# A change to a kernel

A Trainium2 kernel in raw Bass. Each change is traced through the code before it is run; then its result is given, and at the end why.

## The inputs

From the reference program:

~~~python
D_MODEL = 2048
BATCH = 1
SEQ = 256
DEPTH = 2
MIX_WIDTH = D_MODEL
SWA_WIDTH = MIX_WIDTH // 2
DN_WIDTH = MIX_WIDTH - SWA_WIDTH
HEAD_DIM = 64
N_Q_HEADS = SWA_WIDTH // HEAD_DIM
KV_GROUP = 8
N_KV_HEADS = N_Q_HEADS // KV_GROUP
WINDOW = 128
BLOCK = 128
ROPE_THETA = 10000.0
DN_HEAD_DIM = 128
DN_HEADS = DN_WIDTH // DN_HEAD_DIM
CONV_WIDTH = 4
CHUNK = 64
N_EXPERTS = 16
N_GROUPS = 4
EXPERTS_PER_GROUP = N_EXPERTS // N_GROUPS
TOP_K = 2
D_EXPERT = D_MODEL // 4
ALPHA = (2 * DEPTH) ** 0.25
BETA_INIT = (8 * DEPTH) ** -0.25
LN_EPS = 1e-5
RMS_EPS = 1e-6
SWA_KV_DIM = N_KV_HEADS * HEAD_DIM
DN_QKV_DIM = 3 * DN_WIDTH
PROJ_SIZES = (SWA_WIDTH, SWA_KV_DIM, SWA_KV_DIM, DN_QKV_DIM, DN_WIDTH, DN_HEADS, DN_HEADS)
PROJ_DIM = sum(PROJ_SIZES)
kernel_name = "hymba_swa_sink_gdn_grouped_moe_deepnorm"
_drawn_inputs = setup_inputs
def setup_inputs(seed: int = 0) -> dict:
    key = jax.random.key(seed)
    ks = jax.random.split(key, 20)
    f32 = jnp.float32
    def nrm(k, shape, scale):
        return jax.random.normal(k, shape, f32) * scale
    x = nrm(ks[0], (BATCH, SEQ, D_MODEL), 1.0)
    positions = jnp.broadcast_to(jnp.arange(SEQ, dtype=jnp.int32), (BATCH, SEQ))
    w_in = nrm(ks[1], (DEPTH, D_MODEL, PROJ_DIM), D_MODEL ** -0.5)
    attn_sinks = nrm(ks[2], (DEPTH, N_Q_HEADS), 0.5)
    conv_w = nrm(ks[3], (DEPTH, CONV_WIDTH, DN_QKV_DIM), CONV_WIDTH ** -0.5)
    a_log = jnp.log(jax.random.uniform(ks[4], (DEPTH, DN_HEADS), f32, 1.0, 16.0))
    dt = jnp.exp(jax.random.uniform(ks[5], (DEPTH, DN_HEADS), f32, math.log(1e-3), math.log(1e-1)))
    dt_bias = dt + jnp.log(-jnp.expm1(-dt))
    dn_norm_w = 1.0 + nrm(ks[6], (DEPTH, DN_HEAD_DIM), 0.02)
    w_out = nrm(ks[7], (DEPTH, MIX_WIDTH, D_MODEL), MIX_WIDTH ** -0.5 * BETA_INIT)
    ln1_g = 1.0 + nrm(ks[8], (DEPTH, D_MODEL), 0.02)
    ln1_b = nrm(ks[9], (DEPTH, D_MODEL), 0.02)
    router_w = nrm(ks[10], (D_MODEL, N_EXPERTS), D_MODEL ** -0.5)
    router_bias = nrm(ks[11], (N_EXPERTS,), 0.01)
    w_gate = nrm(ks[12], (DEPTH, N_EXPERTS, D_MODEL, D_EXPERT), D_MODEL ** -0.5)
    w_up = nrm(ks[13], (DEPTH, N_EXPERTS, D_MODEL, D_EXPERT), D_MODEL ** -0.5)
    w_down = nrm(ks[14], (DEPTH, N_EXPERTS, D_EXPERT, D_MODEL), D_EXPERT ** -0.5 * BETA_INIT)
    ln2_g = 1.0 + nrm(ks[15], (DEPTH, D_MODEL), 0.02)
    ln2_b = nrm(ks[16], (DEPTH, D_MODEL), 0.02)
    return {"x": x, "positions": positions, "w_in": w_in, "attn_sinks": attn_sinks,
            "conv_w": conv_w, "a_log": a_log, "dt_bias": dt_bias, "dn_norm_w": dn_norm_w,
            "w_out": w_out, "ln1_g": ln1_g, "ln1_b": ln1_b, "router_w": router_w,
            "router_bias": router_bias, "w_gate": w_gate, "w_up": w_up, "w_down": w_down,
            "ln2_g": ln2_g, "ln2_b": ln2_b}
def setup_inputs(seed=0):
    import zlib
    import numpy as np
    out = dict(_drawn_inputs(seed))
    spreads = {}
    factors = {'attn_sinks': 4.108, 'dn_norm_w': 3.969}
    for name, (base, spread) in spreads.items():
        noise = np.random.default_rng([zlib.crc32(name.encode()), seed]).standard_normal(out[name].shape)
        drawn = base * np.exp(spread * noise) if base else spread * noise
        out[name] = jnp.asarray(drawn.astype(out[name].dtype))
    for name, factor in factors.items():
        out[name] = (out[name] * factor).astype(out[name].dtype)
    return out
~~~

## The kernel

This version passes the check below. Parts that the changes do not touch are left out, as marked.

~~~python
from contextlib import ExitStack
import numpy as np
import concourse.bass as bass
from concourse import mybir
F32 = mybir.dt.float32
F32R = mybir.dt.float32r
I32 = mybir.dt.int32
ACT = mybir.ActivationFunctionType
ALU = mybir.AluOpType
AX = mybir.AxisListType
P = 128
WINDOW = 128
HEAD_DIM = 64
ROPE_THETA = 10000.0
# ... lines 15 to 17 left out
SLOTS = 64
# ... lines 19 to 22 left out
        self.sem, self.per = sem, per
    def at(self, turn, n):
        return turn * self.per + n
# ... lines 26 to 28 left out
    def do(self, ins):
        self.n += 1
        return ins.then_inc(self.counted.sem, 1)
    def sync(self):
        self.eng.wait_ge(self.counted.sem, self.counted.at(self.turn, self.n))
    def link(self, ins):
        self.do(ins)
        self.sync()
# ... lines 37 to 39 left out
def bc(ap, axis, n):
    ap = ap.unsqueeze(axis)
    shape = list(ap.shape)
    shape[axis] = n
    return ap.to_broadcast(shape)
def trunk(nc, x_in, positions, w_in, attn_sinks, conv_w, a_log, dt_bias, dn_norm_w, w_out, ln1_g, ln1_b,
          router_w, router_bias, w_gate, w_up, w_down, ln2_g, ln2_b, out):
    depth, D, proj_dim = w_in.shape
    T = x_in.shape[1]
    NT = T // P
    KC = D // P
# ... lines 51 to 57 left out
    n_exp = router_w.shape[1]
# ... lines 59 to 61 left out
    EXTRA = 2 * T // SLOTS
    TURNS = n_exp + EXTRA
    ALPHA = float((2 * depth) ** 0.25)
    HALF = n_dn // 2
    PANEL = 512
# ... lines 67 to 72 left out
    IN_PANELS = [("q", 0), ("q", PANEL), ("kv", off_kv)]
    IN_PANELS += [("dn", off_dn + which * dn_dim + half * PANEL) for half in range(2) for which in range(3)]
    IN_PANELS += [("z", off_z), ("z", off_z + PANEL)]
    N_IN = len(IN_PANELS)
    N_OUT = D // PANEL
    MIX_PIECES = 4 * (N_IN + N_OUT)
    ORDER = [(i, j) for i in range(N_IN) for j in range(4)]
    ORDER += [(i, j) for i in (N_IN, N_IN + 1) for j in range(3)] + [(N_IN, 3), (N_IN + 1, 3)]
    ORDER += [(i, j) for i in (N_IN + 2, N_IN + 3) for j in range(4)]
    assert len(ORDER) == MIX_PIECES
    EXP_PIECES = 12
    assert MIX_PIECES % RING == 0 and EXP_PIECES == 2 * RING
    MIX_USES = MIX_PIECES // RING
    LEVELS = P.bit_length() - 1
    N_FLAGS = 3 * n_exp
    ctx = ExitStack()
    with ctx:
        def sb(name, shape, dt=F32):
            return ctx.enter_context(nc.sbuf_tensor(name, shape, dt))
        def signal(name, per):
            return Signal(ctx.enter_context(nc.semaphore(name)), per)
        ring = sb("ring", [P, RING, PIECE])
        x_nat = sb("x_nat", [P, NT, D])
        x_t = sb("x_t", [P, KC * T])
        xT = x_t[:, :].rearrange("p (c t) -> p c t", c=KC)
        mix_acc = sb("mix_acc", [P, KC * T])
        mixT = mix_acc[:, :].rearrange("p (c t) -> p c t", c=KC)
        acc = mix_acc[:, :].rearrange("p (t d) -> p t d", t=NT)
        region_a = sb("region_a", [P, 7168])
# ... lines 102 to 106 left out
        gate_part = region_a[:, 0:512]
# ... lines 108 to 110 left out
        pick = region_a[:, 1536:1792].rearrange("p (t s) -> p t s", t=NT)
        y_hi = nc.alloc_sbuf_tensor_at("y_hi", [P, D], F32R, offset=region_a_at + 4 * 1792)
        y_lo = nc.alloc_sbuf_tensor_at("y_lo", [P, D], F32R, offset=region_a_at + 4 * (1792 + D))
        scat_rows = nc.alloc_sbuf_tensor_at("scat_rows", [P, NT * P], F32R,
                                            offset=region_a_at + 4 * (1792 + 2 * D))
# ... lines 116 to 126 left out
        ln_par = region_cd[:, 0:2 * D].rearrange("p (g d) -> p g d", g=2)
        slot_gate = sb("slot_gate", [P, 1])
        gate_col = sb("gate_col", [P, NT])
# ... lines 130 to 138 left out
        prob_t = sb("prob_t", [P, 4, 3 * P])
# ... lines 140 to 148 left out
        ident = sb("ident", [P, P])
# ... lines 150 to 154 left out
        slot_id = sb("slot_id", [P, P])
        fold = sb("fold", [P, SLOTS])
        before = sb("before", [P, EPG, EPG])
# ... lines 158 to 161 left out
        inv_freq = sb("inv_freq", [P, HEAD_DIM // 2])
        cos_t = sb("cos_t", [P, NT, HEAD_DIM // 2])
        sin_t = sb("sin_t", [P, NT, HEAD_DIM // 2])
# ... lines 165 to 170 stand in the diff
        w_ab = sb("w_ab", [P, KC, 2 * n_dn])
# ... lines 172 to 186 left out
        stats = sb("stats", [P, NT, D // PANEL, 6])
        mean_var = sb("mean_var", [P, NT, 2])
        ln_s = sb("ln_s", [P, 3, NT])
        r = sb("r", [P, 10, NT, n_exp])
        cmp_a = sb("cmp_a", [P, NT * N_GROUPS, EPG, EPG])
        cmp_b = sb("cmp_b", [P, NT * N_GROUPS, EPG, EPG])
# ... lines 193 to 199 stand in the diff
        ext = sb("ext", [P, 3, EXTRA])
        slot_of = sb("slot_of", [P, NT, TURNS])
        gate_of = sb("gate_of", [P, NT, TURNS])
        turns_f = sb("turns_f", [P, depth + 1])
        turns = sb("turns", [P, depth + 1], I32)
# ... lines 205 to 207 left out
        bank = [ctx.enter_context(nc.psum_tensor(f"bank{i}", [P, PANEL], F32)) for i in range(8)]
# ... lines 209 to 227 stand in the diff
        ab_done = signal("ab_done", 1)
# ... lines 229 to 275 left out
        rms_sqrt = signal("rms_sqrt", 4)
# ... lines 277 to 286 stand in the diff
        member_ready = signal("member_ready", 1)
# ... lines 288 to 296 stand in the diff
        gateup_done = signal("gateup_done", 2)
        gate_read = signal("gate_read", 1)
        up_read = signal("up_read", 1)
        scat_put = signal("scat_put", 8)
        scat_added = signal("scat_added", 8)
        scat_ready = signal("scat_ready", 1)
# ... lines 303 to 307 left out
        y_ready = signal("y_ready", 4)
# ... lines 309 to 314 left out
        def piece(n):
            return ring[:, n % RING, :].rearrange("p (k n) -> p k n", k=4)
# ... lines 317 to 321 left out
        def _(pool):
            s = Steps(pool, pool_steps, 0)
# ... lines 324 to 331 stand in the diff
            s.do(pool.memset(win_mask[:, :], -1e30))
# ... lines 333 to 348 stand in the diff
            select(fold[:, :], ALU.not_equal, 1.0, -SLOTS, [[-1, SLOTS]])
# ... lines 350 to 371 left out
            s.link(pool.iota(iota_i[:, :], pattern=[[0, 2], [1, SLOTS]], base=0, channel_multiplier=0))
# ... lines 373 to 382 stand in the diff
            def load(n, first, src):
                sp.wait_ge(ring_free.sem, first + (n + 1 if n < RING else n + 1 + RING))
                dst = piece(n)
                if src.shape[-1] != PANEL:
                    dst = dst[:, :, 0:src.shape[-1]]
                sp.dma_start(dst, src).then_inc(landed[n % RING].sem, 16)
            def expert(first, le, l=None):
                for j in range(EXP_PIECES):
                    if l is None or j >= RING:
                        sp.wait_ge(ring_free.sem, first + (j + 1))
# ... lines 393 to 406 left out
            with sp.Fori(0, depth) as l:
# ... lines 408 to 411 left out
                for n, (i, j) in enumerate(ORDER):
# ... lines 413 to 417 left out
                    else:
                        c0 = (i - N_IN) * PANEL
# ... lines 420 to 426 stand in the diff
                            .then_inc(small_loaded.sem, 16)
                        for dst, src in ((sinks, attn_sinks), (a_log_b, a_log), (dt_b, dt_bias), (dn_w, dn_norm_w)):
                            sp.dma_start(dst[:, :], row(src)).then_inc(small_loaded.sem, 16)
                    if (i, j) == (N_IN + 2, 0):
                        sp.wait_ge(to_done.sem, to_done.at(l, 4))
                        sp.dma_start(ln_par[:, 0, :], row(ln1_g)).then_inc(ln1_loaded.sem, 16)
# ... lines 433 to 439 stand in the diff
                    expert(first_e + e * EXP_PIECES, l * n_exp + e)
                sp.wait_ge(route_ready.sem, l + 1)
                sp.sem_inc(route_seen.sem, 1)
                more = sp.value_load(extra_n[0:1, bass.ds(l, 1)], min_val=0, max_val=EXTRA)
                with sp.If(more > 0):
# ... lines 445 to 452 stand in the diff
        def _(pe):
            pe.wait_ge(consts.sem, 1)
            def transposes(g, src, dst):
# ... lines 456 to 473 stand in the diff
                def k_step(i, k):
                    kind = IN_PANELS[i][0] if i < N_IN else "out"
                    j, kk = k // 4, k % 4
                    n = ORDER.index((i, j))
                    if k == 0:
                        if 2 <= i <= 10:
                            pe.wait_ge(proj_read.sem, proj_read.at(l, i - 1))
                        if i in (11, 12):
                            pe.wait_ge(z_read.sem, z_read.at(l, i - 10))
                        if i > 12:
                            pe.wait_ge(proj_read.sem, proj_read.at(l, i - 3))
                    if i in (11, 12) and k in (8, 12):
                        pe.wait_ge(to_read.sem, to_read.at(l, k // 2 - 2))
                    if kk == 0:
                        arrived(n, uses)
# ... lines 489 to 497 stand in the diff
                        for c in range(4):
# ... lines 499 to 504 left out
                            if k == KC - 1 and c == 1:
                                m.then_inc(proj_done.sem, 1)
                    else:
                        lhs = mixT if kind == "out" else xT
                        for t in range(NT):
# ... lines 510 to 513 left out
                            if k == KC - 1 and t == 0:
                                m.then_inc(proj_done.sem, 1)
# ... lines 516 to 529 stand in the diff
                for t in range(NT):
# ... lines 531 to 710 left out
                    turn_out(half)
# ... lines 712 to 723 stand in the diff
                m.then_inc(logit_done.sem, 1)
# ... lines 725 to 728 left out
                pe.matmul(bank[5][:, n_exp:2 * n_exp], ones[:, :], member[:, 0, :], start=False, stop=True)
# ... lines 730 to 737 stand in the diff
                            pe.wait_ge(scat_added.sem, added)
# ... lines 739 to 745 left out
                def scatter(i, last=False):
                    for n in range(8):
# ... lines 748 to 750 left out
                        if n >= 6:
                            pe.wait_ge(scat_added.sem, scat_added.at(i + l, n - 5))
                        pe.matmul(bank[SCAT_BANKS[n]][:, :], scat[:, t, :], y_hi[:, c * PANEL:(c + 1) * PANEL],
                                  start=True, stop=False)
                        pe.matmul(bank[SCAT_BANKS[n]][:, :], scat[:, t, :], y_lo[:, c * PANEL:(c + 1) * PANEL],
# ... lines 756 to 761 stand in the diff
# ... lines 762 to 768 left out
                    for w in range(2):
                        for j in range(4):
                            n = 4 * w + j
                            here(n)
                            for kk in range(4):
                                k = 4 * j + kk
                                side = k % 2
# ... lines 776 to 796 left out
                    for pair in range(2):
                        for c in range(4):
                            for side in range(2):
# ... lines 800 to 805 left out
                                if pair == 1 and c == side == 0:
                                    m.then_inc(ring_free.sem, 2)
                            if pair == 1:
                                m.then_inc(down_done.sem, 1)
                pe.wait_ge(scat_ready.sem, turns1 + (l + 1))
                pe.wait_ge(y_ready.sem, (turns1 + (l + 1)) * 4)
                pe.wait_ge(gather_read.sem, (turns1 + l) * 2 + 2)
                scatter(turns1, last=True)
        @block.scalar
        def _(act):
            act.wait_ge(consts.sem, 1)
            act.wait_ge(rope_dve.sem, 1)
# ... lines 818 to 833 stand in the diff
                act.activation(gates[:, 8], gates[:, 9], ACT.Exp, scale=-1.0).then_inc(ab_act.sem, 1)
# ... lines 835 to 906 left out
                for half in range(2):
# ... lines 908 to 930 left out
                    for t in range(NT):
                        act.wait_ge(to_done.sem, to_done.at(l, 2 * half + t + 1))
                        c = q_dim // P + half * HALF
# ... lines 934 to 965 stand in the diff
                    act.wait_ge(scat_put.sem, scat_put.at(i + l, 8))
                    act.activation(slot_gate[:, :], bank[0][:, NT * P:NT * P + 1], ACT.Copy)
                    act.activation(scat_rows[:, :], bank[0][:, 0:NT * P], ACT.Copy).then_inc(scat_ready.sem, 1)
# ... lines 969 to 971 left out
                    for c in range(4):
                        act.wait_ge(down_done.sem, i * 4 + (c + 1))
                        if c == 0:
# ... lines 975 to 988 stand in the diff
            big = 1.5 * 2.0 ** 23
            parts = (6.28125, 1.93500518798828125e-3, 3.0199159819e-07)
            for j, shift in ((1, 0.0), (2, 0.25)):
                s.link(ts(ang[:, 3], ang[:, 0], 1.0 / (2.0 * np.pi), shift, ALU.mult, ALU.add))
                s.link(ts(ang[:, 3], ang[:, 3], big, -big, ALU.add, ALU.add))
                src = ang[:, 0]
                for part in parts:
                    s.link(stt(out=ang[:, j], in0=ang[:, 3], scalar=-part, in1=src, op0=ALU.mult, op1=ALU.add))
                    src = ang[:, j]
                if j == 2:
                    s.link(ts(ang[:, j], ang[:, j], float(np.pi / 2), None, ALU.add))
                s.link(ts(ang[:, j], ang[:, j], SIN_LIMIT, -SIN_LIMIT, ALU.min, ALU.max))
# ... lines 1001 to 1017 stand in the diff
                    a = rot_a[:, 0:n].rearrange("p (h d) -> p h d", h=2 * heads)
                    b = rot_b[:, 0:n].rearrange("p (h d) -> p h d", h=2 * heads)
                    src = ps.rearrange("p (h d) -> p h d", h=2 * heads)
# ... lines 1021 to 1155 left out
                for half in range(2):
# ... lines 1157 to 1209 left out
                    for t in range(NT):
# ... lines 1211 to 1213 left out
                        dve.tensor_reduce(rms[:, 0], sq, AX.X, ALU.add).then_inc(rms_arg.sem, 1)
                        dve.wait_ge(rms_sqrt.sem, rms_sqrt.at(l, n + 1))
                        s.link(dve.reciprocal(rms[:, 2], rms[:, 1]))
                        s.link(tt(o[:, t], o[:, t], bc(rms[:, 2], 2, P), ALU.mult))
# ... lines 1218 to 1256 stand in the diff
                s.link(ts(r[:, 0], r[:, 0], 1.0, None, ALU.add))
# ... lines 1258 to 1284 left out
                slot1 = r[:, 7]
# ... lines 1286 to 1291 stand in the diff
                s.sync()
                s.link(dve.tensor_copy(cum[:, 0, :], flags[:, :]))
                side, step = 0, 1
                while step < N_FLAGS:
                    s.do(dve.tensor_copy(cum[:, 1 - side, 0:step], cum[:, side, 0:step]))
                    s.link(tt(cum[:, 1 - side, step:], cum[:, side, step:], cum[:, side, 0:N_FLAGS - step], ALU.add))
                    side, step = 1 - side, 2 * step
# ... lines 1299 to 1305 left out
                s.do(dve.tensor_copy(extra_n[:, bass.ds(l, 1)], cum[:, side, N_FLAGS - 1:N_FLAGS]))
# ... lines 1307 to 1314 stand in the diff
                    s.link(dve.tensor_reduce(slot_of[:, t, n_exp:], h1, AX.X, ALU.add))
# ... lines 1316 to 1318 left out
                    s.link(ts(slot_of[:, t, n_exp:], slot_of[:, t, n_exp:], -1.0, None, ALU.add))
# ... lines 1320 to 1348 stand in the diff
                    dve.tensor_copy(up_part, bank[3][:, :]).then_inc(up_read.sem, 1)
                    pick_tokens(turn + 1).then_inc(pick_ready.sem, 1)
# ... lines 1351 to 1355 left out
                    for c in range(4):
                        dve.wait_ge(hi_ready.sem, i * 4 + (c + 1))
# ... lines 1358 to 1368 stand in the diff
def kernel(**inputs):
# ... lines 1370 to 1384 left out
~~~

## The check

Each version is built for the chip and then run in the instruction-level simulator with its race detector on. The run must end, and the outputs must be finite and agree with the reference within bounds. A version can fail by a data race, a semaphore race, a deadlock, NaN or inf, wrong values, a read of memory that it has not written, or a refusal by the build. The simulator fills memory that was never written with NaN and refuses most reads of bytes that still belong to an earlier tile.

## Change 1, to the kernel above

~~~diff
--- before.py
+++ after.py
@@ -165,6 +165,7 @@
         ang = sb("ang", [P, 4, NT, HEAD_DIM // 2])
         pos_i = sb("pos_i", [P, NT], I32)
         pos_f = sb("pos_f", [P, NT])
+        zero = sb("zero", [P, 1])
         eps_dn = sb("eps_dn", [P, 3])
         w_rout = sb("w_rout", [P, KC, n_exp])
         b_rout = sb("b_rout", [P, n_exp])
@@ -193,7 +194,7 @@
         gr = sb("gr", [P, 3, NT, N_GROUPS])
         cum = sb("cum", [P, 2, N_FLAGS])
         flags = sb("flags", [P, N_FLAGS])
-        route_tmp = prob_t[:, :, :].rearrange("p a c -> p (a c)")[:, 0:2 * EXTRA * N_FLAGS + EXTRA * n_exp]
+        route_tmp = region_a[:, 0:2 * EXTRA * N_FLAGS + EXTRA * n_exp]
         hot = route_tmp[:, 0:EXTRA * N_FLAGS].rearrange("p (j i) -> p j i", j=EXTRA)
         hot_w = route_tmp[:, EXTRA * N_FLAGS:2 * EXTRA * N_FLAGS].rearrange("p (j i) -> p j i", j=EXTRA)
         hot_e = route_tmp[:, 2 * EXTRA * N_FLAGS:].rearrange("p (j e) -> p j e", j=EXTRA)
@@ -209,19 +210,20 @@
         consts = signal("consts", 0)
         pool_steps = signal("pool_steps", 0)
         once_loaded = signal("once_loaded", 0)
+        pos_loaded = signal("pos_loaded", 0)
         rope_act = signal("rope_act", 0)
         rope_dve = signal("rope_dve", 0)
         dve_setup = signal("dve_setup", 0)
         ring_free = signal("ring_free", 0)
         landed = [signal(f"landed{i}", 0) for i in range(2 * RING)]
-        layer_open = signal("layer_open", 1)
+        layer_open = signal("layer_open", 4)
         small_loaded = signal("small_loaded", 96)
         taps_done = signal("taps_done", 1)
         ln1_loaded = signal("ln1_loaded", 32)
         ln2_loaded = signal("ln2_loaded", 32)
         xt_done = signal("xt_done", 16)
-        xt_act = signal("xt_act", 8)
-        xt_dve = signal("xt_dve", 8)
+        xt_act = signal("xt_act", 10)
+        xt_dve = signal("xt_dve", 6)
         proj_done = signal("proj_done", 2 * (N_IN + N_OUT))
         proj_read = signal("proj_read", N_IN + N_OUT - 2)
         z_read = signal("z_read", 2)
@@ -277,10 +279,9 @@
         dn_out = signal("dn_out", 4)
         to_done = signal("to_done", 4)
         to_read = signal("to_read", 4)
-        res_ready = signal("res_ready", 2)
+        var_ready = signal("var_ready", 4)
         ln_sqrt = signal("ln_sqrt", 4)
-        ln_fac = signal("ln_fac", 4)
-        ln_norm = signal("ln_norm", 4)
+        acc_ready = signal("acc_ready", 1)
         ln_done = signal("ln_done", 4)
         logit_done = signal("logit_done", 1)
         logit_exp = signal("logit_exp", 1)
@@ -288,9 +289,10 @@
         rank_done = signal("rank_done", 1)
         route_ready = signal("route_ready", 1)
         route_seen = signal("route_seen", 1)
+        open_seen = signal("open_seen", 1)
         moe_open = signal("moe_open", 1)
         act_steps = signal("act_steps", 5)
-        dve_steps = signal("dve_steps", 348)
+        dve_steps = signal("dve_steps", 345)
         gather_done = signal("gather_done", 2)
         gather_read = signal("gather_read", 2)
         pick_ready = signal("pick_ready", 1)
@@ -324,8 +326,15 @@
             def select(ap, op, fill, base, pattern):
                 s.link(pool.affine_select(out=ap, in_=ap, compare_op=op, fill=fill, base=base,
                                           pattern=pattern, channel_multiplier=1))
+            s.do(pool.memset(ident[:, :], 0.0))
+            s.do(pool.memset(turns[:, :], 0))
+            for i in range(HEAD_DIM // 2):
+                f = np.float32(1.0) / np.power(np.float32(ROPE_THETA), np.float32(2 * i / HEAD_DIM))
+                s.do(pool.memset(inv_freq[:, i:i + 1], float(f)))
+            s.sync()
+            select(ident[:, :], ALU.not_equal, 1.0, 0, [[-1, P]])
+            pool.sem_inc(consts.sem, 1)
             s.do(pool.memset(ones[:, :], 1.0))
-            s.do(pool.memset(ident[:, :], 0.0))
             s.do(pool.memset(tri[:, :], 0.0))
             s.do(pool.memset(tri_strict[:, :], 0.0))
             s.do(pool.memset(level_mask[:, :, :], 0.0))
@@ -333,16 +342,12 @@
             s.do(pool.memset(fold[:, :], 0.0))
             s.do(pool.memset(before[:, :, :], 0.0))
             s.do(pool.memset(flag_off[:, :], 0.0))
-            s.do(pool.memset(turns[:, :], 0))
             s.do(pool.memset(turns_f[:, :], 0.0))
+            s.do(pool.memset(zero[:, :], 0.0))
             s.do(pool.memset(eps_dn[:, 0:1], float(dk * RMS_EPS)))
             s.do(pool.memset(eps_dn[:, 1:2], RMS_EPS))
             s.do(pool.memset(eps_dn[:, 2:3], LN_EPS))
-            for i in range(HEAD_DIM // 2):
-                f = np.float32(1.0) / np.power(np.float32(ROPE_THETA), np.float32(2 * i / HEAD_DIM))
-                s.do(pool.memset(inv_freq[:, i:i + 1], float(f)))
             s.sync()
-            select(ident[:, :], ALU.not_equal, 1.0, 0, [[-1, P]])
             select(tri[:, :], ALU.is_gt, 1.0, 0, [[-1, P]])
             select(tri_strict[:, :], ALU.is_ge, 1.0, 0, [[-1, P]])
             select(fold[:, :], ALU.not_equal, 1.0, 0, [[-1, SLOTS]])
@@ -373,10 +378,10 @@
             pool.tensor_copy(slot_id[:, :], iota_i[:, :]).then_inc(consts.sem, 1)
         @block.sync
         def _(sp):
+            with nc.allow_non_contiguous_dma(reason="256 positions, one for each token's partition"):
+                sp.dma_start(pos_i[:, :], positions.rearrange("b (t p) -> p (b t)", p=P)).then_inc(pos_loaded.sem, 16)
             for t in range(NT):
                 sp.dma_start(x_nat[:, t, :], x_in[0, t * P:(t + 1) * P, :]).then_inc(once_loaded.sem, 16)
-            with nc.allow_non_contiguous_dma(reason="256 positions, one for each token's partition"):
-                sp.dma_start(pos_i[:, :], positions.rearrange("b (t p) -> p (b t)", p=P)).then_inc(once_loaded.sem, 16)
             sp.dma_start(w_rout[:, :, :], router_w.rearrange("(k p) e -> p k e", p=P)).then_inc(once_loaded.sem, 16)
             sp.dma_start(b_rout[:, :], router_bias.partition_broadcast(P)).then_inc(once_loaded.sem, 16)
             sp.wait_ge(consts.sem, 1)
@@ -420,7 +425,8 @@
                         load(n, first, w_out_v[bass.ds(l, 1), :, 4 * j:4 * j + 4, c0:c0 + PANEL]
                              .rearrange("a p k n -> (a p) k n"))
                     if (i, j) == (0, 3):
-                        sp.wait_ge(layer_open.sem, l + 1)
+                        sp.wait_ge(layer_open.sem, layer_open.at(l, 4))
+                        sp.sem_inc(open_seen.sem, 1)
                         sp.dma_start(w_ab[:, :, :], w_in_v[bass.ds(l, 1), :, :, off_ab:off_ab + 2 * n_dn]
                                      .rearrange("a p k n -> (a p) k n")).then_inc(small_loaded.sem, 16)
                         sp.dma_start(taps_nat[:, :], conv_w[bass.ds(l, 1)].rearrange("a w (c p) -> (a w c) p", p=P))\
@@ -433,7 +439,7 @@
                         sp.dma_start(ln_par[:, 1, :], row(ln1_b)).then_inc(ln1_loaded.sem, 16)
                 first_e = sp.snap(l * MIX_PIECES + turns0 * EXP_PIECES + MIX_PIECES)
                 expert(first_e, l * n_exp, l)
-                sp.wait_ge(ln_done.sem, ln_done.at(l, 2))
+                sp.wait_ge(ln_done.sem, ln_done.at(l, 4))
                 sp.dma_start(ln_par[:, 0, :], row(ln2_g)).then_inc(ln2_loaded.sem, 16)
                 sp.dma_start(ln_par[:, 1, :], row(ln2_b)).then_inc(ln2_loaded.sem, 16)
                 with sp.Fori(1, n_exp) as e:
@@ -445,8 +451,8 @@
                     with sp.Fori(0, more) as j:
                         e = sp.value_load(extra_e[0:1, bass.ds(j, 1)], min_val=0, max_val=n_exp - 1)
                         expert(first_e + (n_exp + j) * EXP_PIECES, l * n_exp + e)
-            sp.wait_ge(layer_open.sem, depth + 1)
             for t in range(NT):
+                sp.wait_ge(layer_open.sem, layer_open.at(depth, 2 * t + 2))
                 sp.dma_start(out[0, t * P:(t + 1) * P, :], x_nat[:, t, :]).then_inc(stored.sem, 16)
             sp.wait_ge(stored.sem, 16 * NT)
         @block.tensor
@@ -456,18 +462,18 @@
                 for j in range(4):
                     last = pe.transpose(dst[:, j * P:(j + 1) * P], src(j), ident[:, :])
                 return last
-            def turn_x(l, rnd):
-                for g in range(8):
-                    t, c = g // 4, 4 * (g % 4)
-                    transposes(g, lambda j: x_nat[:, t, (c + j) * P:(c + j + 1) * P], bank[g])\
-                        .then_inc(xt_done.sem, 1)
+            def turn_x(g, rnd, dst):
+                t, c = g // 4, 4 * (g % 4)
+                transposes(g, lambda j: x_nat[:, t, (c + j) * P:(c + j + 1) * P], dst).then_inc(xt_done.sem, 1)
             with pe.Fori(0, depth) as l:
-                pe.wait_ge(layer_open.sem, l + 1)
+                pe.wait_ge(layer_open.sem, layer_open.at(l, 1))
                 turns0 = pe.value_load(turns[0:1, bass.ds(l, 1)], min_val=0, max_val=depth * TURNS)
                 uses = pe.snap(l * MIX_USES + turns0)
                 def arrived(n, before_):
                     pe.wait_ge(landed[n % RING].sem, (before_ + (n // RING + 1)) * 16)
-                turn_x(l, 0)
+                for g in range(8):
+                    pe.wait_ge(layer_open.sem, layer_open.at(l, g // 2 + 1))
+                    turn_x(g, 0, bank[g])
                 pe.wait_ge(xt_act.sem, xt_act.at(l, 4))
                 pe.wait_ge(xt_dve.sem, xt_dve.at(l, 4))
                 owed = [2]
@@ -489,9 +495,8 @@
                     b = [bank[2 * (i % 2)], bank[2 * (i % 2) + 1]]
                     width = 2 * kv_dim if kind == "kv" else PANEL
                     w = piece(n)
-                    last_panel = i == N_IN + N_OUT - 1
                     def settle(m):
-                        if kk == 0 and owed[0] and not (last_panel and j == 3):
+                        if kk == 0 and owed[0]:
                             m.then_inc(ring_free.sem, owed[0])
                             owed[0] = 0
                     if kind == "dn":
@@ -516,14 +521,29 @@
                     if k == KC - 1:
                         m.then_inc(proj_done.sem, 1)
                         owed[0] += 1
-                    elif kk == 3 and last_panel and j == 2:
-                        owed[0] += 1
                     elif kk == 3:
                         m.then_inc(ring_free.sem, 1)
+                def last_panel():
+                    i = N_IN + N_OUT - 1
+                    pe.wait_ge(proj_read.sem, proj_read.at(l, i - 3))
+                    for t in range(NT):
+                        for k in range(KC):
+                            j, kk = k // 4, k % 4
+                            n = ORDER.index((i, j))
+                            if t == kk == 0:
+                                arrived(n, uses)
+                            m = pe.matmul(bank[2 * (i % 2) + t][:, :], mixT[:, k, t * P:(t + 1) * P],
+                                          piece(n)[:, kk, :], start=(k == 0), stop=(k == KC - 1))
+                            if t == k == 0:
+                                m.then_inc(ring_free.sem, owed[0])
+                            if t == 1 and kk == 3 and j < 2:
+                                m.then_inc(ring_free.sem, 1)
+                        m.then_inc(proj_done.sem, 1)
                 def panel(i, first=0, end=KC):
                     for k in range(first, end):
                         k_step(i, k)
                 panel(0)
+                pe.wait_ge(consts.sem, 2)
                 panel(1)
                 panel(2)
                 pe.wait_ge(small_loaded.sem, small_loaded.at(l, 96))
@@ -712,12 +732,16 @@
                 panel(11, 12)
                 panel(12, 12)
                 panel(13)
-                panel(14)
-                pe.wait_ge(ln_done.sem, ln_done.at(l, 2))
-                turn_x(l, 1)
-                pe.wait_ge(xt_act.sem, xt_act.at(l, 8))
-                pe.wait_ge(xt_dve.sem, xt_dve.at(l, 8))
+                last_panel()
                 for t in range(NT):
+                    for g in range(4 * t, 4 * t + 4):
+                        pe.wait_ge(ln_done.sem, ln_done.at(l, g // 2 + 1))
+                        if g >= 6:
+                            pe.wait_ge(xt_act.sem, xt_act.at(l, 4 + g - 5))
+                        turn_x(g, 1, bank[[2, 3, 6, 7, 0, 1, 2, 3][g]])
+                    pe.wait_ge(xt_act.sem, xt_act.at(l, 8 + 2 * t))
+                    if t:
+                        pe.wait_ge(xt_dve.sem, xt_dve.at(l, 6))
                     for k in range(KC):
                         m = pe.matmul(bank[4][:, t * n_exp:(t + 1) * n_exp], xT[:, k, t * P:(t + 1) * P],
                                       w_rout[:, k, :], start=(k == 0), stop=(k == KC - 1))
@@ -730,8 +754,6 @@
                 pe.matmul(bank[5][:, 2 * n_exp:3 * n_exp], ones[:, :], member[:, 0, :], start=True, stop=False)
                 pe.matmul(bank[5][:, 2 * n_exp:3 * n_exp], ones[:, :], member[:, 1, :], start=False, stop=True)\
                     .then_inc(rank_done.sem, 1)
-                pe.wait_ge(moe_open.sem, l + 1)
-                turns1 = pe.value_load(turns[0:1, bass.ds(l + 1, 1)], min_val=1, max_val=depth * TURNS)
                 def gather(added=None):
                     for c in range(KC):
                         if c == 8 and added is not None:
@@ -756,6 +778,8 @@
                                   start=False, stop=True).then_inc(scat_put.sem, 1)
                 pe.wait_ge(pick_ready.sem, turns0 + (l + 1))
                 gather()
+                pe.wait_ge(moe_open.sem, l + 1)
+                turns1 = pe.value_load(turns[0:1, bass.ds(l + 1, 1)], min_val=1, max_val=depth * TURNS)
                 with pe.Fori(turns0, turns1) as i:
                     uses_e = pe.snap((l + 1) * MIX_USES + i)
                     def here(j):
@@ -818,16 +842,16 @@
             act.activation(sin_t[:, :, :], ang[:, 1], ACT.Sin).then_inc(rope_act.sem, 1)
             act.activation(cos_t[:, :, :], ang[:, 2], ACT.Sin).then_inc(rope_act.sem, 1)
             with act.Fori(0, depth) as l:
-                act.wait_ge(layer_open.sem, l + 1)
+                act.wait_ge(layer_open.sem, layer_open.at(l, 4))
                 s = Steps(act, act_steps, l)
-                def read_x(rnd):
-                    for g in range(0, 8, 2):
-                        t, c = g // 4, 4 * (g % 4)
-                        act.wait_ge(xt_done.sem, xt_done.at(l, 8 * rnd + g + 1))
-                        act.activation(xT[:, c:c + 4, t * P:(t + 1) * P],
-                                       bank[g][:, :].rearrange("p (c t) -> p c t", c=4), ACT.Copy)\
-                            .then_inc(xt_act.sem, 1)
-                read_x(0)
+                def read_x(g, rnd, src):
+                    t, c = g // 4, 4 * (g % 4)
+                    act.wait_ge(xt_done.sem, xt_done.at(l, 8 * rnd + g + 1))
+                    act.activation(xT[:, c:c + 4, t * P:(t + 1) * P],
+                                   src[:, :].rearrange("p (c t) -> p c t", c=4), ACT.Copy).then_inc(xt_act.sem, 1)
+                for g in range(0, 8, 2):
+                    read_x(g, 0, bank[g])
+                act.wait_ge(consts.sem, 2)
                 act.wait_ge(ab_dve.sem, ab_dve.at(l, 1))
                 act.activation(gates[:, 1], gates[:, 0], ACT.Exp, scale=-1.0).then_inc(ab_act.sem, 1)
                 s.do(act.activation(gates[:, 7, 0], a_log_b[:, :], ACT.Exp))
@@ -934,32 +958,34 @@
                         act.activation(mixT[:, c:c + HALF, t * P:(t + 1) * P],
                                        bank[4 + t][:, :].rearrange("p (c t) -> p c t", c=4), ACT.Copy)\
                             .then_inc(to_read.sem, 1)
-                def layer_norm(rnd, src):
+                def deviations(rnd):
                     for t in range(NT):
                         n = 2 * rnd + t
-                        act.wait_ge(res_ready.sem, res_ready.at(l, rnd + 1))
+                        act.wait_ge(var_ready.sem, var_ready.at(l, n + 1))
                         act.activation(ln_s[:, 0, t:t + 1], mean_var[:, t, 1:2], ACT.Sqrt, bias=eps_dn[:, 2:3])\
                             .then_inc(ln_sqrt.sem, 1)
-                    for t in range(NT):
-                        n = 2 * rnd + t
-                        act.wait_ge(ln_fac.sem, ln_fac.at(l, n + 1))
-                        act.activation(src[:, t, :], src[:, t, :], ACT.Identity, bias=ln_s[:, 2, t:t + 1],
-                                       scale=ln_s[:, 1, t:t + 1]).then_inc(ln_norm.sem, 1)
-                layer_norm(0, x_nat)
-                act.wait_ge(ln_done.sem, ln_done.at(l, 2))
-                read_x(1)
+                deviations(0)
+                for g in (0, 1, 2, 3, 4, 6):
+                    read_x(g, 1, bank[[2, 3, 6, 7, 0, 1, 2, 3][g]])
                 act.wait_ge(logit_done.sem, logit_done.at(l, 1))
                 act.activation(r[:, 0].rearrange("p t e -> p (t e)"), bank[4][:, 0:NT * n_exp], ACT.Exp, scale=-1.0)\
                     .then_inc(logit_exp.sem, 1)
-                act.wait_ge(moe_open.sem, l + 1)
+                act.activation(scat_rows[:, :], zero[:, 0:1].to_broadcast([P, NT * P]), ACT.Copy)\
+                    .then_inc(scat_ready.sem, 1)
+                act.activation(y_hi[:, :], zero[:, 0:1].to_broadcast([P, D]), ACT.Copy)
+                act.activation(y_lo[:, :], zero[:, 0:1].to_broadcast([P, D]), ACT.Copy).then_inc(y_ready.sem, 4)
+                for t in range(NT):
+                    m = act.activation(acc[:, t, :], x_nat[:, t, :], ACT.Copy, scale=ALPHA)
+                m.then_inc(acc_ready.sem, 1)
                 turns0 = act.value_load(turns[0:1, bass.ds(l, 1)], min_val=0, max_val=depth * TURNS)
-                turns1 = act.value_load(turns[0:1, bass.ds(l + 1, 1)], min_val=1, max_val=depth * TURNS)
                 def gather_out(n):
                     for b in range(2):
                         act.wait_ge(gather_done.sem, n * 2 + (b + 1))
                         act.activation(xg_t[:, 8 * b:8 * b + 8, :].rearrange("p c s -> p (c s)"), bank[b][:, :],
                                        ACT.Copy).then_inc(gather_read.sem, 1)
                 gather_out(turns0 + l)
+                act.wait_ge(moe_open.sem, l + 1)
+                turns1 = act.value_load(turns[0:1, bass.ds(l + 1, 1)], min_val=1, max_val=depth * TURNS)
                 with act.Fori(turns0, turns1) as i:
                     act.wait_ge(gateup_done.sem, i * 2 + 1)
                     act.activation(gate_part, bank[2][:, :], ACT.Copy).then_inc(gate_read.sem, 1)
@@ -975,14 +1001,14 @@
                             act.wait_ge(scat_ready.sem, i + (l + 2))
                         act.activation(y_hi[:, c * PANEL:(c + 1) * PANEL], bank[4 + c][:, :], ACT.Copy,
                                        scale=slot_gate[:, 0:1]).then_inc(hi_ready.sem, 1)
-                layer_norm(1, acc)
+                deviations(1)
                 s.close()
         @block.vector
         def _(dve):
             tt, ts, stt = dve.tensor_tensor, dve.tensor_scalar, dve.scalar_tensor_tensor
             s = Steps(dve, dve_setup, 0)
             dve.wait_ge(consts.sem, 1)
-            dve.wait_ge(once_loaded.sem, 16 * 5)
+            dve.wait_ge(pos_loaded.sem, 16)
             s.link(dve.tensor_copy(pos_f[:, :], pos_i[:, :]))
             for t in range(NT):
                 s.link(ts(ang[:, 0, t, :], inv_freq[:, :], pos_f[:, t:t + 1], None, ALU.mult))
@@ -1001,17 +1027,18 @@
             dve.sem_inc(rope_dve.sem, 1)
             dve.wait_ge(rope_act.sem, 2)
             dve.sem_inc(ring_free.sem, 2 * RING - 2)
-            dve.sem_inc(layer_open.sem, 1)
+            dve.wait_ge(once_loaded.sem, 16 * 4)
+            dve.sem_inc(layer_open.sem, 4)
             with dve.Fori(0, depth) as l:
-                dve.wait_ge(layer_open.sem, l + 1)
                 s = Steps(dve, dve_steps, l)
-                def read_x(rnd):
-                    for g in range(1, 8, 2):
-                        t, c = g // 4, 4 * (g % 4)
-                        dve.wait_ge(xt_done.sem, xt_done.at(l, 8 * rnd + g + 1))
-                        dve.tensor_copy(xT[:, c:c + 4, t * P:(t + 1) * P],
-                                        bank[g][:, :].rearrange("p (c t) -> p c t", c=4)).then_inc(xt_dve.sem, 1)
-                read_x(0)
+                def read_x(g, rnd, src):
+                    t, c = g // 4, 4 * (g % 4)
+                    dve.wait_ge(xt_done.sem, xt_done.at(l, 8 * rnd + g + 1))
+                    dve.tensor_copy(xT[:, c:c + 4, t * P:(t + 1) * P],
+                                    src[:, :].rearrange("p (c t) -> p c t", c=4)).then_inc(xt_dve.sem, 1)
+                for g in range(1, 8, 2):
+                    read_x(g, 0, bank[g])
+                dve.wait_ge(consts.sem, 2)
                 def rope(ps, t, heads, out_ap):
                     v = ps.rearrange("p (h r d) -> p h r d", h=heads, r=2)
                     n = heads * HEAD_DIM
@@ -1218,39 +1245,42 @@
                         s.link(tt(o[:, t], o[:, t], bc(dn_w[:, :], 1, HALF), ALU.mult))
                         zz = z_act[:, t, half * PANEL:(half + 1) * PANEL].rearrange("p (h c) -> p h c", h=HALF)
                         tt(o[:, t], o[:, t], zz, ALU.mult).then_inc(dn_out.sem, 1)
-                for i in range(N_OUT):
-                    for t in range(NT):
-                        dve.wait_ge(proj_done.sem, proj_done.at(l, 2 * (N_IN + i) + t + 1))
-                        xs = x_nat[:, t, i * PANEL:(i + 1) * PANEL]
-                        s.do(stt(out=xs, in0=xs, scalar=ALPHA, in1=bank[2 * ((N_IN + i) % 2) + t][:, :],
-                                 op0=ALU.mult, op1=ALU.add))
+                def statistics(t, c, src):
+                    s.do(dve.bn_stats(stats[:, t, c, :], src[:, t, c * PANEL:(c + 1) * PANEL]))
+                def add_panel(i, t):
+                    dve.wait_ge(proj_done.sem, proj_done.at(l, 2 * (N_IN + i) + t + 1))
+                    xs = x_nat[:, t, i * PANEL:(i + 1) * PANEL]
+                    s.do(stt(out=xs, in0=xs, scalar=ALPHA, in1=bank[2 * ((N_IN + i) % 2) + t][:, :],
+                             op0=ALU.mult, op1=ALU.add))
+                def layer_norm(rnd, t, src, loaded, signal_to):
+                    s.sync()
+                    s.do(dve.memset(ln_s[:, :, t], 0.0))
+                    dve.bn_aggr(mean_var[:, t, :], stats[:, t, :, :]).then_inc(var_ready.sem, 1)
+                    dve.wait_ge(var_ready.sem, var_ready.at(l, 2 * rnd + t + 1))
+                    dve.wait_ge(loaded.sem, loaded.at(l, 32))
+                    s.do(stt(out=x_nat[:, t, :], in0=src[:, t, :], scalar=mean_var[:, t, 0:1], in1=ln_par[:, 0, :],
+                             op0=ALU.subtract, op1=ALU.mult))
+                    dve.wait_ge(ln_sqrt.sem, ln_sqrt.at(l, 2 * rnd + t + 1))
+                    s.link(dve.reciprocal(ln_s[:, 1, t:t + 1], ln_s[:, 0, t:t + 1]))
+                    for side in range(2):
+                        cols = slice(side * D // 2, (side + 1) * D // 2)
+                        stt(out=x_nat[:, t, cols], in0=x_nat[:, t, cols], scalar=ln_s[:, 1, t:t + 1],
+                            in1=ln_par[:, 1, cols], op0=ALU.mult, op1=ALU.add).then_inc(signal_to.sem, 1)
+                for i in range(N_OUT - 1):
+                    for t in range(NT):
+                        add_panel(i, t)
                     s.sync()
                     dve.sem_inc(proj_read.sem, 1)
-                def layer_norm(rnd, src, loaded):
-                    for t in range(NT):
-                        for c in range(D // PANEL):
-                            s.do(dve.bn_stats(stats[:, t, c, :], src[:, t, c * PANEL:(c + 1) * PANEL]))
+                    for t in range(NT):
+                        statistics(t, i, x_nat)
+                for t in range(NT):
+                    add_panel(N_OUT - 1, t)
                     s.sync()
-                    s.do(dve.memset(ln_s[:, :, :], 0.0))
-                    s.do(dve.bn_aggr(mean_var[:, 0, :], stats[:, 0, :, :]))
-                    dve.bn_aggr(mean_var[:, 1, :], stats[:, 1, :, :]).then_inc(res_ready.sem, 1)
-                    for t in range(NT):
-                        n = 2 * rnd + t
-                        dve.wait_ge(ln_sqrt.sem, ln_sqrt.at(l, n + 1))
-                        s.link(dve.reciprocal(ln_s[:, 1, t:t + 1], ln_s[:, 0, t:t + 1]))
-                        stt(out=ln_s[:, 2, t:t + 1], in0=mean_var[:, t, 0:1], scalar=-1.0,
-                            in1=ln_s[:, 1, t:t + 1], op0=ALU.mult, op1=ALU.mult).then_inc(ln_fac.sem, 1)
-                    dve.wait_ge(loaded.sem, loaded.at(l, 32))
-                    for t in range(NT):
-                        n = 2 * rnd + t
-                        dve.wait_ge(ln_norm.sem, ln_norm.at(l, n + 1))
-                        s.link(tt(x_nat[:, t, :], src[:, t, :], ln_par[:, 0, :], ALU.mult))
-                        tt(x_nat[:, t, :], x_nat[:, t, :], ln_par[:, 1, :], ALU.add).then_inc(ln_done.sem, 1)
-                layer_norm(0, x_nat, ln1_loaded)
-                dve.wait_ge(ln_done.sem, ln_done.at(l, 2))
-                read_x(1)
-                for t in range(NT):
-                    s.do(ts(acc[:, t, :], x_nat[:, t, :], ALPHA, None, ALU.mult))
+                    statistics(t, N_OUT - 1, x_nat)
+                    layer_norm(0, t, x_nat, ln1_loaded, ln_done)
+                dve.sem_inc(proj_read.sem, 1)
+                read_x(5, 1, bank[1])
+                read_x(7, 1, bank[3])
                 score, sel, rank, top, member, wsel = (r[:, i] for i in range(6))
                 gate = r[:, 6]
                 dve.wait_ge(logit_exp.sem, logit_exp.at(l, 1))
@@ -1286,6 +1316,15 @@
                 pos = bank[5][:, 0:2 * n_exp].rearrange("p (t e) -> p t e", t=NT)
                 s.link(ts(slot1, pos, 1.0, None, ALU.add))
                 s.link(tt(slot1, slot1, member, ALU.mult))
+                s.do(ts(slot_of[:, :, 0:n_exp], slot1, -1.0, None, ALU.add))
+                s.do(dve.tensor_copy(gate_of[:, :, 0:n_exp], gate))
+                s.sync()
+                def pick_tokens(col):
+                    dve.tensor_copy(gate_col[:, :], gate_of[:, :, bass.ds(col, 1)].rearrange("p t a -> p (t a)"))
+                    for t in range(NT):
+                        m = ts(pick[:, t, :], slot_id[:, :], slot_of[:, t, bass.ds(col, 1)], None, ALU.is_equal)
+                    return m
+                pick_tokens(0).then_inc(pick_ready.sem, 1)
                 for tau in range(3):
                     s.do(ts(flags[:, tau * n_exp:(tau + 1) * n_exp], bank[5][:, 2 * n_exp:3 * n_exp],
                             SLOTS * (tau + 1) + 0.5, None, ALU.is_gt))
@@ -1307,8 +1346,6 @@
                 s.link(dve.tensor_copy(ext[:, 2, 0:1], cum[:, side, N_FLAGS - 1:N_FLAGS]))
                 s.link(tt(hot_e[:, :, :], hot[:, :, 0:n_exp], hot[:, :, n_exp:2 * n_exp], ALU.add))
                 s.link(tt(hot_e[:, :, :], hot_e[:, :, :], hot[:, :, 2 * n_exp:3 * n_exp], ALU.add))
-                s.do(ts(slot_of[:, :, 0:n_exp], slot1, -1.0, None, ALU.add))
-                s.do(dve.tensor_copy(gate_of[:, :, 0:n_exp], gate))
                 for t in range(NT):
                     h1 = hot_w[:, :, 0:n_exp]
                     s.link(tt(h1, hot_e[:, :, :], bc(slot1[:, t, :], 1, EXTRA), ALU.mult))
@@ -1320,29 +1357,19 @@
                 s.link(ts(turn_n[:, :], ext[:, 2, 0:1], float(n_exp), None, ALU.add))
                 s.link(ts(ext[:, 2, 0:1], ext[:, 2, 0:1], turns_f[:, 0:1], float(n_exp), ALU.add, ALU.add))
                 s.do(dve.tensor_copy(turns_f[:, 0:1], ext[:, 2, 0:1]))
-                s.link(dve.memset(gate_part, 0.0))
-                dve.tensor_copy(scat_rows[:, :], gate_part[:, 0:NT * P]).then_inc(scat_ready.sem, 1)
-                dve.tensor_copy(y_hi[:, :].rearrange("p (a c) -> p a c", a=4), bc(gate_part, 1, 4))
-                dve.tensor_copy(y_lo[:, :].rearrange("p (a c) -> p a c", a=4), bc(gate_part, 1, 4))\
-                    .then_inc(y_ready.sem, 4)
                 s.link(dve.tensor_copy(turns[:, bass.ds(l + 1, 1)], ext[:, 2, 0:1]))
+                dve.wait_ge(acc_ready.sem, acc_ready.at(l, 1))
                 dve.sem_inc(route_ready.sem, 1)
                 dve.sem_inc(moe_open.sem, 1)
                 turns0 = dve.value_load(turns[0:1, bass.ds(l, 1)], min_val=0, max_val=depth * TURNS)
                 turns1 = dve.value_load(turns[0:1, bass.ds(l + 1, 1)], min_val=1, max_val=depth * TURNS)
                 n_turns = dve.value_load(turn_n[0:1, 0:1], min_val=n_exp, max_val=TURNS - 1)
-                def pick_tokens(col):
-                    dve.tensor_copy(gate_col[:, :], gate_of[:, :, bass.ds(col, 1)].rearrange("p t a -> p (t a)"))
-                    for t in range(NT):
-                        m = ts(pick[:, t, :], slot_id[:, :], slot_of[:, t, bass.ds(col, 1)], None, ALU.is_equal)
-                    return m
-                def add_scattered(i):
-                    for n in range(8):
+                def add_scattered(i, tiles=range(NT)):
+                    for n in range(4 * tiles[0], 4 * tiles[-1] + 4):
                         t, c = n // 4, n % 4
                         dve.wait_ge(scat_put.sem, scat_put.at(i + l, n + 1))
                         a = acc[:, t, c * PANEL:(c + 1) * PANEL]
                         tt(a, bank[[1, 4, 5, 6, 7, 3, 1, 4][n]][:, :], a, ALU.add).then_inc(scat_added.sem, 1)
-                pick_tokens(0).then_inc(pick_ready.sem, 1)
                 with dve.Fori(0, n_turns) as turn:
                     i = dve.snap(turns0 + turn)
                     dve.wait_ge(gateup_done.sem, i * 2 + 2)
@@ -1358,11 +1385,13 @@
                         cols = slice(c * PANEL, (c + 1) * PANEL)
                         stt(out=y_lo[:, cols], in0=bank[4 + c][:, :], scalar=slot_gate[:, 0:1], in1=y_hi[:, cols],
                             op0=ALU.mult, op1=ALU.subtract).then_inc(y_ready.sem, 1)
-                add_scattered(turns1)
-                dve.wait_ge(scat_added.sem, scat_added.at(turns1 + l, 8))
-                layer_norm(1, acc, ln2_loaded)
-                dve.wait_ge(ln_done.sem, ln_done.at(l, 4))
-                dve.sem_inc(layer_open.sem, 1)
+                for t in range(NT):
+                    add_scattered(turns1, [t])
+                    dve.wait_ge(scat_added.sem, scat_added.at(turns1 + l, 4 * t + 4))
+                    for c in range(4):
+                        statistics(t, c, acc)
+                    layer_norm(1, t, acc, ln2_loaded, layer_open)
+                dve.wait_ge(layer_open.sem, layer_open.at(l + 1, 4))
                 s.close()
 _INS = ["x", "positions", "w_in", "attn_sinks", "conv_w", "a_log", "dt_bias", "dn_norm_w", "w_out", "ln1_g",
         "ln1_b", "router_w", "router_bias", "w_gate", "w_up", "w_down", "ln2_g", "ln2_b"]
~~~

### Trace

1. The diff, hunk by hunk.
- New `zero` [P,1].
- `route_tmp` (`hot`, `hot_w`, `hot_e`) moves from `prob_t` to `region_a`.
- New `pos_loaded`, `var_ready`, `acc_ready`, `open_seen`; `layer_open` per 4, `xt_act` 10, `xt_dve` 6, `dve_steps` 345.
- Pool: `ident`, `turns`, `inv_freq` first, then `consts` +1; final `consts` is 2.
- SP: positions on their own semaphore; waits on `layer_open` and `ln_done` at 4; stores per tile.
- PE: `turn_x` per group; `last_panel`; round 1 into banks [2,3,6,7,0,1,2,3]; `moe_open` wait moved after the first `gather()`.
- ACT: `deviations`; zero fills of `scat_rows`, `y_hi`, `y_lo`; `acc` scaling; `gather_out` ahead of `moe_open`.
- DVE: per-tile `layer_norm`; `pick_tokens(0)` moved early; zero fills removed; `add_scattered` per tile.

2. Sizes. T=256, NT=2, KC=16, EXTRA=8, N_FLAGS=48. `route_tmp` is 2·8·48+8·16 = 896 columns: `hot` 0:384, `hot_w` 384:768, `hot_e` 768:896. `pick` is 1536:1792, `y_hi` 1792:3840, `y_lo` 3840:5888, `scat_rows` 5888:6144. None of these four meets 0:896. `gate_part` (0:512) does. The views at lines 102–106 and 108–110, and the home of `xg_t`, are left out.

3. Does `gate_part` collide with `hot`? ACT writes `gate_part` inside `act.Fori(turns0, turns1)`, after `act.wait_ge(moe_open.sem, l + 1)`. DVE raises `moe_open` after `s.link(dve.tensor_copy(turns[...]))`, which has waited for all counted routing steps. The next layer's `hot` writes come after the whole MoE loop. Ordered. `gather_out(turns0 + l)` now writes `xg_t` while DVE works on `hot`; whether they share bytes rests on left-out lines.

4. `consts`. Pool does `select(ident...)` as `s.link`, then `pool.sem_inc(consts.sem, 1)`, so value 1 follows completion of `ident`, `turns`, `inv_freq`. SP, PE, ACT, DVE read `turns` or `ident` behind `consts>=1`. `zero` and `eps_dn` are written before the second increment; ACT reads them after `act.wait_ge(consts.sem, 2)`. PE panel 0 uses no printed constant. Value 1 can only come from the first increment, since the second follows it on Pool after an `s.sync()`.

5. `layer_open`. DVE adds 4 at setup after `once_loaded>=64` (two x tiles, `w_rout`, `b_rout` = 4·16). Each layer adds 2 tiles × 2 sides = 4. l=0: PE waits 1,1,1,2,2,3,3,4,4. l=1: 5..8. Group g reads tile g//4, columns (g%4)·512; increments run t0/side0, t0/side1, t1/side0, t1/side1, which matches g//2+1. Stores wait `at(2,2)`=10 and `at(2,4)`=12; the total is 4+8=12. Reachable. DVE closes the layer with `at(l+1,4)` = 8, 12.

6. Round 0 at l=1: PE transposes into bank g while DVE still adds tile 1's scatter? `add_scattered` reads banks [1,4,5,6] for tile 0 and [7,3,1,4] for tile 1. g=0 writes bank 0 and g=1 writes bank 1, both after `layer_open>=5`, which only proves tile 0's first half normalised. DVE then runs `add_scattered(turns1, [1])`: n=6 waits `scat_put` 7 and reads bank 1.

7. Following that through. PE order: `scatter(last=True)` n=6 matmuls into `bank[SCAT_BANKS[6]]` after `scat_added` 1; PE finishes n=7 and enters layer 1. `layer_open` reaches 5 when tile 0's side-0 `stt` completes. PE then runs g=0 (bank 0) and g=1, wait `at(1, 0+1)`=5, into `bank[1]`. DVE still has tile 0 side 1, then n=4 (bank 7), n=5 (bank 3), n=6: `tt(a, bank[1], a, ALU.add)`. PE waits on nothing from DVE between 5 and the g=1 transposes, and DVE's read of bank 1 waits only on `scat_put`. The PE write of bank 1 and the DVE read are unordered. In time, eight transposes take a few microseconds, as do three DVE ops of 1024, 512 and 512 columns, so they may even overlap. The Trainium skill, "PSUM — Partial Sum Buffer", states that two engines on one bank and quadrant collide. g=2 (bank 2) and g=3 (bank 3) wait 6, tile 0 side 1, and bank 3 is read by DVE n=5 afterwards: a second unordered pair. g=4 waits 7, after all tile 1 adds, so bank 4 is safe. The DVE bank list is printed, so the finding does not depend on `SCAT_BANKS`. The body of `transposes` opens at left-out line 455 region only with its signature; the printed body has no wait. The PE `scatter` body has left-out lines for `last`, but a wait there on `scat_added` up to 8 would need DVE's tile 1 adds, and printed is only `n - 5` for n≥6, i.e. values 1 and 2.

8. Earlier faults in layer 0? `last_panel`: i=14, banks 0+t. It waits `proj_read` 11, as `k_step` did for i>12. `ring_free`: owed 1 from panel 13, plus j=0,1 at t=1: 3. The old path gave owed 1 at k=0, k=3, k=7, and kept j=2, j=3 back: 3. Equal. At t=1, k=15 j=3, so only `proj_done` rides on that matmul. `owed` is rebuilt as [2] each layer.

9. Round 1 banks. g=0,1 into banks 2,3 after `ln_done` 1, which follows DVE's reads of panel 13 (banks 2,3). g=4 into bank 0 after `ln_done` 3; g=5 into bank 1, read by `add_panel(3,1)` before `ln_done` 3. g=6,7 wait `xt_act` 5,6 (reads of g=0,1). Logits t=0 wait `xt_act` 8 (g 0..3); t=1 wait 10 and `xt_dve` 6. Counts: 4+6=10, 4+2=6. The last users of banks 6,7 are in left-out lines. ACT runs `deviations(0)` for both tiles before `read_x`; DVE's tile 1 variance does not need xT. No cycle.

10. `layer_norm`. `memset(ln_s[:, :, t])` precedes `bn_aggr`'s increment on the in-order DVE, and ACT writes `ln_s[:,0,t]` after `var_ready`. `s.link(reciprocal)` waits for the preceding `stt` too. (x−μ)·g·rstd+b is the right formula. `dve_steps`: old per round 8+2+2+2=14, ×2 =28, plus 8 adds, 2 acc, 1 memset = 39. New: per tile 3, ×4 =12, 16 statistics, 8 adds = 36. 348−3 = 345 agrees.

11. ACT `acc` write aliases `mixT`; it follows `logit_done`, after PE's `last_panel` and `ln_done` 4. DVE waits `acc_ready` before `moe_open`. ACT's activation writing F32R `scat_rows` and `y_hi` is already printed in the loop; a zero-step broadcast input of an SBUF free dim is an element step. `ln2` load waits `ln_done` 4, after the last `ln_par` read.

12. PE's early `gather()` writes banks 0,1 after `pick_ready`; DVE read bank 1 in `read_x(5, ...)` earlier on its queue. ACT read bank 0 before `logit_exp`. Closed.

13. Weighing. Counts agree, no cycle appears, and layer 0 shows no printed fault; an overlap of `xg_t` with `route_tmp` is undecided and would also be a data race. At the step from layer 0 to layer 1, PE's transposes into banks 1 and 3 are unordered with DVE's tile 1 `add_scattered` reads, on every schedule. The forecast is a data race on PSUM.

Verdict before the run: it fails with a data race (chance of passing: 6 in 100).

### Result

The version failed with a data race.

~~~text
PsumBankConflict: PSUM bank conflict (core 0): PE WRITE(bank1) and the earlier DVE READ(bank1) both use PSUM bank 1, partitions 0-31, and nothing orders them: the earlier instruction is DVE instruction #774 and engine PE is only synchronized with DVE instructions through #770.
Prior Instruction I-5369 : DVE TensorTensor wait:S[scat_put]>=R[DVE_tmp_5366] out=[dt.float32@mix_acc_set+3072:[[4096, 128], [1, 512]]] in=[dt.float32@bank1_set:[[512, 128], [1, 512]], dt.float32@mix_acc_set+3072:[[4096, 128], [1, 512]]] op=AluOpType.add  update:S[scat_added]++1
Current Instruction I-1026 :  PE Matmult wait:S[layer_open]>=R[PE_tmp_1006] out=[dt.float32@bank1_set:[[512, 128], [1, 128]]] in=[dt.float32@ident_set:[[128, 128], [1, 128]], dt.float32@x_nat_set+512:[[4096, 128], [1, 128]]] start_tensor_calc=True stop_tensor_calc=True is_transpose=True tile_size=(128, 128) tile_position=(0, 0) 
~~~

## Trying a fix

Steps 6 and 7 found this: the PE write to bank1 behind `layer_open` is the g=1 transpose, and DVE #774 is the n=6 add. Tile 0's groups need banks outside 7, 3, 1, 4; permuting round 0 keeps the early start and frees bank 3 too.

~~~diff
--- before.py
+++ after.py
@@ -474,5 +474,5 @@
                 for g in range(8):
                     pe.wait_ge(layer_open.sem, layer_open.at(l, g // 2 + 1))
-                    turn_x(g, 0, bank[g])
+                    turn_x(g, 0, bank[[0, 2, 5, 6, 1, 3, 4, 7][g]])
                 pe.wait_ge(xt_act.sem, xt_act.at(l, 4))
                 pe.wait_ge(xt_dve.sem, xt_dve.at(l, 4))
@@ -851,5 +851,5 @@
                                    src[:, :].rearrange("p (c t) -> p c t", c=4), ACT.Copy).then_inc(xt_act.sem, 1)
                 for g in range(0, 8, 2):
-                    read_x(g, 0, bank[g])
+                    read_x(g, 0, bank[[0, 2, 5, 6, 1, 3, 4, 7][g]])
                 act.wait_ge(consts.sem, 2)
                 act.wait_ge(ab_dve.sem, ab_dve.at(l, 1))
@@ -1038,5 +1038,5 @@
                                     src[:, :].rearrange("p (c t) -> p c t", c=4)).then_inc(xt_dve.sem, 1)
                 for g in range(1, 8, 2):
-                    read_x(g, 0, bank[g])
+                    read_x(g, 0, bank[[0, 2, 5, 6, 1, 3, 4, 7][g]])
                 dve.wait_ge(consts.sem, 2)
                 def rope(ps, t, heads, out_ap):
~~~

Groups 0 to 3 take banks 0, 2, 5 and 6, whose DVE reads precede the first `layer_open` increment of `layer_norm(1, ...)`. Groups 4 to 7 take 1, 3, 4 and 7 behind the third increment, after every tile 1 add. Counts stay, and panel 0 still waits for all eight reads. Left-out users of banks 4 to 7, and `xg_t` against `route_tmp`, remain the risk; a pass is likely. Chance of passing: 84 in 100.

The patched version passed the check.

The pass confirms that the new order of banks cures the fault; the patched version was not run on a chip. It adds no wait and gives up no overlap of the change. Another place would be a PE wait on `scat_added` before the g=1 and g=3 transposes, at the price of part of the early start. All three edits are needed together, since writer and readers must name the same bank.

## Why change 1 failed

The rule comes from the message and from the Trainium skill, "PSUM — Partial Sum Buffer": two engines on one bank and quadrant need a semaphore between them. Before the change, DVE raised `layer_open` once at the end of each layer, after all eight adds and `ln_done.at(l, 4)`.

A chip is exposed too (not run): an early transpose overwrites the scattered rows, and an overlap raises `PSUM_COLLISION`.

The trace in hindsight. Steps 6 and 7 decided it and named the reported pair.

One remark in step 7 is false: "opens at left-out line 455 region only with its signature". The whole body of `transposes` is printed, and it has no wait.

Step 7 also rested on left-out lines of `scatter`; the message settles that no wait there orders the reported pair. Its "few microseconds" was a guess. The bank 3 pair is not in the message; the patched version takes it away as well. The doubts over `xg_t` (step 3) and over banks 6 and 7 in round 1 (step 9) rested on left-out lines. The patch leaves those parts as they were, and the passing run reported no race in them.

To carry over. When one end-of-layer signal is split into per-tile increments so that the next stage starts early, list the PSUM banks that the signalling engine still reads or writes after each increment and compare them with the banks that the released engine reads or writes at that count.
